# A change to a kernel

A Trainium2 kernel in Tile. Each change is traced through the code before it is run; then its result is given, and at the end why.

## The inputs

From the reference program:

~~~python
D_MODEL = 1024
BATCH = 1
SEQ = 1024
DEPTH = 1
GRID_W = 64
CTX_LEN = 256
EPS = 1e-6
CONV_W = 4
N_BRANCH = 3
S5_WIDTH = D_MODEL // 2
S5_GROUP = 16
S5_GROUPS = S5_WIDTH // S5_GROUP
S5_STATE = 64
M2_HEAD_DIM = 64
M2_INNER = D_MODEL
M2_HEADS = M2_INNER // M2_HEAD_DIM
M2_GROUPS = 4
M2_HPG = M2_HEADS // M2_GROUPS
M2_STATE = 64
M2_CHUNK = 128
M2_CONV_DIM = M2_INNER + 2 * M2_GROUPS * M2_STATE
LRU_WIDTH = D_MODEL // 2
LRU_BLOCKS = 8
LRU_BLOCK = LRU_WIDTH // LRU_BLOCKS
LRU_C = 8.0
N_EXPERTS = 16
CAPACITY = 2
D_EXPERT = D_MODEL
D_IN = S5_WIDTH + M2_INNER + M2_CONV_DIM + 2 * M2_HEADS + 2 * LRU_WIDTH + N_BRANCH * D_MODEL
kernel_name = 'hybrid_s5_ssd_rglru_ecmoe_diffusion'
~~~

The reference program's inputs, by name, type and shape:

~~~text
x: float32 [1, 1024, 1024]
c: float32 [1, 1024]
ctx: float32 [1, 256, 1024]
c_ctx: float32 [1024]
w_mod: float32 [1, 1024, 6144]
b_mod: float32 [1, 6144]
norm1_g: float32 [1, 1024]
norm2_g: float32 [1, 1024]
w_in: float32 [1, 1024, 7200]
s5_lam_re: float32 [1, 2, 32, 64]
s5_lam_im: float32 [1, 2, 32, 64]
s5_log_step: float32 [1, 2, 32]
s5_b_re: float32 [1, 2, 32, 64, 16]
s5_b_im: float32 [1, 2, 32, 64, 16]
s5_c_re: float32 [1, 2, 32, 16, 64]
s5_c_im: float32 [1, 2, 32, 16, 64]
s5_d: float32 [1, 512]
s5_w_glu: float32 [1, 512, 2048]
m2_conv_w: float32 [1, 4, 1536]
m2_conv_b: float32 [1, 1536]
m2_dt_bias: float32 [1, 2, 16]
m2_a_log: float32 [1, 2, 16]
m2_d: float32 [1, 16]
m2_norm_g: float32 [1, 1024]
m2_w_out: float32 [1, 1024, 1024]
lru_conv_w: float32 [1, 4, 512]
lru_conv_b: float32 [1, 512]
lru_w_a: float32 [1, 2, 8, 64, 64]
lru_b_a: float32 [1, 2, 512]
lru_w_x: float32 [1, 2, 8, 64, 64]
lru_b_x: float32 [1, 2, 512]
lru_lam: float32 [1, 2, 512]
lru_w_out: float32 [1, 512, 1024]
w_o: float32 [1, 1024, 1024]
moe_w_router: float32 [1, 1024, 16]
moe_w1: float32 [1, 16, 1024, 1024]
moe_w3: float32 [1, 16, 1024, 1024]
moe_w2: float32 [1, 16, 1024, 1024]
final_norm_g: float32 [1024]
~~~

## The kernel

This version passes the check below. Parts that the changes do not touch are left out, as marked.

~~~python
import math
from contextlib import ExitStack
import concourse.bass as bass
import concourse.tile as tile
from concourse import mybir
from concourse._compat import with_exitstack
F32 = mybir.dt.float32
F32R = mybir.dt.float32r
U32 = mybir.dt.uint32
I32 = mybir.dt.int32
AF = mybir.ActivationFunctionType
ALU = mybir.AluOpType
AX = mybir.AxisListType
PSUM = bass.MemoryType.PSUM
DRAM = bass.MemoryType.DRAM
P = 128
D = 1024
KC = 8
S = 1024
SC = 256
ST = S + SC
EPS = 1e-6
WPRI = 1500
T5B = 7
LHI, LLO = 80.0, -300.0
FMIN = 1.2e-38
NTASK = (3, 3, 2, 3, 3, 3, 3, 2)
NEP = 4
NHI = 4
NMG = 2
GD = (3, 4)
H4 = (1, 5, 10)
RW4 = 2
PCH = 600
FB = 1
LST = (2, 0, 1, 1, 1, 1, 1, 0) * 4
HXP = (1, 4, 7)
HXC = (0, 2, 4, 6)
NER = 8
FJ = 2
NPRE = 0
NSL = 2
LAG = 2
MEN = {mybir.EngineType.DVE, mybir.EngineType.Pool, mybir.EngineType.Activation, mybir.EngineType.PE}
FPL = (0, 2)
EXT = ("ysm", "fg", "ysm", "fg")
GRP = ((2,), (2,), (2,), (2,))
S5B = {"Pm": 1, "Gt": 2, "co": 1, "si": 1, "rho": 1, "M": 2}
TWO_PI = 2.0 * math.pi
INV_2PI = 1.0 / TWO_PI
MAGIC = 1.5 * 2.0 ** 23
RC1 = 6.28125
RC2 = TWO_PI - RC1
OFF_U, OFF_Z, OFF_XBC, OFF_DT, OFF_XL, OFF_GL, OFF_G = 0, 512, 1536, 3072, 3104, 3616, 4128
def dap(t, off, dims):
    return bass.AP(tensor=t.tensor, offset=t.offset + off, ap=[list(d) for d in dims])
@with_exitstack
def backbone(ctx: ExitStack, tc: tile.TileContext, I, out, dbg=None, stop=None):
    nc = tc.nc
    V, A, G, T, Y = nc.vector, nc.scalar, nc.gpsimd, nc.tensor, nc.sync
    def emit(name, t, dt=F32):
        if dbg is None:
            return
        shape = tuple(t.shape)
        o = nc.dram_tensor("dbg_" + name, shape, dt, kind="ExternalOutput").ap()
        Y.dma_start(o, t)
        dbg.append("dbg_" + name)
    cp = ctx.enter_context(tc.tile_pool(name="const", bufs=1))
    dr = ctx.enter_context(tc.tile_pool(name="dram", bufs=1, space=DRAM))
    wstack = ctx.enter_context(ExitStack())
    wp = wstack.enter_context(tc.tile_pool(name="wp", bufs=2, reuse_waits="tile"))
    psstack = ctx.enter_context(ExitStack())
    psp = psstack.enter_context(tc.tile_pool(name="psp", bufs=1, space=PSUM, reuse_waits="tile"))
    bankh = [lambda nm: psp.tile([P, 512], F32, tag="b", name=nm, bufs=5)]
    def bank(name):
        return bankh[0](name)
    def pbank(name):
        return psp.tile([P, 512], F32, tag="pp", name=name, bufs=2)
    ident = cp.tile([P, P], F32, name="ident")
    jp = cp.tile([P, P], F32, name="jp")
    G.iota(jp, pattern=[[1, P]], base=0, channel_multiplier=-1, allow_small_or_imprecise_dtypes=True)
    V.tensor_scalar(ident, jp, 0.0, None, op0=ALU.is_equal)
    mle = cp.tile([P, P], F32, name="mle")
    V.tensor_scalar(mle, jp, 0.0, None, op0=ALU.is_ge)
    mge = cp.tile([P, P], F32, name="mge")
    V.tensor_scalar(mge, jp, 0.0, None, op0=ALU.is_le)
    ones = cp.tile([P, P], F32, name="ones")
    V.memset(ones, 1.0)
    mhalf = cp.tile([P, 1], F32, name="mhalf")
    V.memset(mhalf, -0.5)
    pcols = cp.tile([P, P], F32, name="pcols")
    ccols = cp.tile([P, 64], F32, name="ccols")
    scc = cp.tile([P, KC, 2], F32, name="scc")
    dt = cp.tile([P, 320], F32, name="dt")
    dtb = cp.tile([P, 1], F32, name="dtb")
    PC = {}
    def pc(nm, k):
        return pcols[:, PC[nm] + k:PC[nm] + k + 1]
    def rstd_of(ssq, v, n=1):
        a, c = v[:, 0:n], v[:, n:2 * n]
        V.tensor_scalar(a, ssq, 1.0 / D, EPS, op0=ALU.mult, op1=ALU.add)
        G.tensor_tensor(c, a, mhalf.to_broadcast([P, n]), op=ALU.pow)
        return c
    def load_w(src, ld, col, m, nk, nm):
        with tc.high_priority(offset=WPRI):
            raw = wp.tile([P, nk, m], F32, tag="raw", name="raw_" + nm, bufs=3)
            Y.dma_start(raw, dap(src, col, [[ld, P], [P * ld, nk], [1, m]]))
            hi = wp.tile([P, nk, m], F32R, tag="whi", name="whi_" + nm, bufs=2)
            lo = wp.tile([P, nk, m], F32R, tag="wlo", name="wlo_" + nm, bufs=2)
            A.copy(hi, raw)
            V.tensor_sub(lo, raw, hi.bitcast(F32))
        return hi, lo
    p0x = tc.alloc_tile_pool(name="p0x", bufs=1, reuse_waits="tile", side="right")
    gs = p0x.tile([P, 8, 2], F32, name="gs")
    modT = p0x.tile([P, 16, 2], F32, name="modT")
    xts = [p0x.tile([P, D], F32, name=f"xt{i}") for i in range(10)]
    xh0 = p0x.tile([P, KC, S], F32, name="xh0")
    craw = p0x.tile([P, KC, 2], F32, name="craw")
    prow = p0x.tile([P, P], F32, name="prow")
    crow = p0x.tile([64, P], F32, name="crow")
    ss = p0x.tile([P, 10], F32, name="ss")
    wdt = p0x.tile([P, KC, 32], F32, name="wdt")
    xc0 = p0x.tile([P, KC, SC], F32, name="xc0")
    pre = {}
    def x_load(i):
        Y.dma_start(xts[i], dap(I["x"] if i < 8 else I["ctx"], (i % 8) * P * D, [[D, P], [1, D]]))
    def x_norm(i):
        xt = xts[i]
        jk = p0x.tile([P, D], mybir.dt.bfloat16, tag="jk", name=f"jk{i}", bufs=1)
        A.activation(jk, xt, AF.Square, accum_out=ss[:, i:i + 1])
        v = p0x.tile([P, 2], F32, tag="v", name=f"v{i}", bufs=10)
        V.tensor_scalar(xt, xt, rstd_of(ss[:, i:i + 1], v), None, op0=ALU.mult)
    with tc.high_priority(offset=20000):
        with tc.tile_pool(name="p0", bufs=1, reuse_waits="tile") as p0:
            wms = [p0.tile([P, 2048], F32, name=f"wm{j}") for j in range(KC)]
# ... lines 136 to 179 left out
            mrow = p0x.tile([98, 512], F32, name="mrow")
# ... lines 181 to 191 left out
        hp = hstack.enter_context(tc.tile_pool(name="hp", bufs=1, reuse_waits="tile"))
        hxh = [hp.tile([P, S], F32R, name=f"hxh{k}") for k in range(KC)]
        hxl = [hp.tile([P, S], F32R, name=f"hxl{k}") for k in range(KC)]
        cstack = ExitStack()
        hcp = cstack.enter_context(tc.tile_pool(name="hcp", bufs=1, reuse_waits="tile"))
        hch = [hcp.tile([P, SC], F32R, name=f"hch{k}") for k in range(KC)]
        hcl = [hcp.tile([P, SC], F32R, name=f"hcl{k}") for k in range(KC)]
        def modulate(k, e, src, t, hh, ll, E):
            A.activation(hh, src, AF.Identity, bias=modT[:, k, e:e + 1], scale=gs[:, k, e:e + 1])
            V.tensor_scalar(t, src, gs[:, k, e:e + 1], modT[:, k, e:e + 1], op0=ALU.mult, op1=ALU.add)
            E.tensor_sub(ll, t, hh.bitcast(F32))
# ... lines 203 to 214 left out
        pdt = psp.tile([P, 512], F32, tag="pm", name="pdt", bufs=1)
# ... lines 216 to 235 left out
    def mm3(ps, wh, wl, xh, xl, nk, first=True, last=True):
        for k in range(nk):
            T.matmul(ps, wh(k), xh(k), start=(first and k == 0), stop=False)
            T.matmul(ps, wh(k), xl(k), start=False, stop=False)
            T.matmul(ps, wl(k), xh(k), start=False, stop=(last and k == nk - 1))
    def proj_chunk(w, m, nm, evac, c):
        t0, n, xh, xl, s0 = ((0, 512, hxh, hxl, 0), (512, 512, hxh, hxl, 512), (1024, 256, hch, hcl, 0))[c]
        ps = pbank(f"pj_{nm}_{t0}")
        mm3(ps[:m, :n], lambda k: w[0][:, k, :], lambda k: w[1][:, k, :], lambda k: xh[k][:, s0:s0 + n], lambda k: xl[k][:, s0:s0 + n], KC)
        with tc.high_priority(offset=WPRI):
            evac(ps, t0, n)
    def proj(col, m, joint, nm, evac):
        w = load_w(I["w_in"], 7200, col, m, KC, nm)
        for c in range(3 if joint else 2):
            proj_chunk(w, m, nm, evac, c)
    s5_dram = dr.tile([4, P, S], F32, name="s5_dram")
    xcd = [dr.tile([P, 1283], F32, name=f"xcd{t}") for t in range(4)]
    gld = [dr.tile([P, S], F32, name=f"gld{t}") for t in range(4)]
    xbcd = [dr.tile([P, 2, S], F32, name=f"xbcd{t}") for t in range(4)]
    bcd = [dr.tile([P, 2, S], F32, name=f"bcd{t}") for t in range(4)]
    xed = dr.tile([10, P, 4, 512], F32, name="xed")
    btd = dr.tile([10, P, 256], F32, name="btd")
    szd = [dr.tile([P, 2, S], F32, name=f"szd{t}") for t in range(4)]
    with tc.tile_pool(name="p1", bufs=1, reuse_waits="tile") as p1:
        NT = 19
        lam = p1.tile([P, 2, 32], F32, name="lam")
        pl = bank("pl")
        for e, nm in enumerate(("s5_lam_re", "s5_lam_im")):
            ln = p1.tile([32, 2, 64], F32, tag="ln", name=f"ln{e}", bufs=2)
# ... lines 265 to 267 left out
        step = p1.tile([P, 32], F32, name="step")
# ... lines 269 to 271 left out
        arai = p1.tile([P, 2, 32], F32, name="arai")
        V.tensor_mul(arai, lam, step[:, None, :].to_broadcast([P, 2, 32]))
        a8 = p1.tile([P, 2, 32], F32, name="a8")
        V.tensor_scalar(a8, arai, 8.0, None, op0=ALU.mult)
        nA = p1.tile([P, NT], F32, name="nA")
# ... lines 277 to 284 left out
        nJ = p1.tile([P, 160], F32, name="nJ")
# ... lines 286 to 289 left out
        r8 = p1.tile([P, 32], F32, name="r8")
        A.activation(r8, a8[:, 0], AF.Exp)
        mca = p1.tile([P, 32, 32], F32, name="mca")
        V.tensor_mul(mca, a8[:, 0, :, None].to_broadcast([P, 32, 32]), nJ[:, None, 0:32].to_broadcast([P, 32, 32]))
        A.activation(mca, mca, AF.Exp)
        pidx = p1.tile([64, 4], F32, name="pidx")
        G.iota(pidx[:, 0:1], pattern=[[1, 1]], base=0, channel_multiplier=1, allow_small_or_imprecise_dtypes=True)
        par = p1.tile([64, 2], F32, name="par")
# ... lines 298 to 302 left out
        eye16 = p1.tile([64, 16], F32, name="eye16")
        V.reduce_sum(eye16, ident[0:64, 0:64].rearrange("p (g o) -> p o g", o=16), axis=AX.X)
        d16 = p1.tile([64, 8], F32, name="d16")
        Y.dma_start(d16, dap(I["s5_d"], 0, [[1, 64], [64, 8]]))
        def sincos(ang, tmp, co, si):
            V.tensor_scalar(tmp, ang, INV_2PI, MAGIC, op0=ALU.mult, op1=ALU.add)
            V.tensor_scalar(tmp, tmp, MAGIC, None, op0=ALU.subtract)
            V.scalar_tensor_tensor(ang, tmp, -RC1, ang, op0=ALU.mult, op1=ALU.add)
            V.scalar_tensor_tensor(ang, tmp, -RC2, ang, op0=ALU.mult, op1=ALU.add)
            V.tensor_scalar(ang, ang, -math.pi, math.pi, op0=ALU.max, op1=ALU.min)
            A.activation(si, ang, AF.Sin)
            A.activation(tmp, ang, AF.Sin, scale=0.5)
            A.activation(tmp, tmp, AF.Square)
            V.tensor_scalar(co, tmp, -2.0, 1.0, op0=ALU.mult, op1=ALU.add)
        pw = p1.tile([P, 2, 32, NT], F32, name="pw")
        if True:
            shp = [P, 32, NT]
            q5 = lambda nm, n: p1.tile([P, 640], F32, tag="tt", name=nm, bufs=4)[:, 0:n]
            q4 = lambda nm, n: p1.tile([P, 512], F32, tag="td", name=nm, bufs=5)[:, 0:n]
# ... lines 322 to 347 left out
            cB = p1.tile([P, 3, 32, 16], F32, name="cB")
# ... lines 349 to 362 left out
            Cn = p1.tile([P, 2, 512], F32, name="Cn")
            for e, nm in enumerate(("s5_c_re", "s5_c_im")):
                cb_ = bank(f"cb{e}")
                for b in range(4):
                    ct_ = p1.tile([P, 2, 64], F32, tag="ln", name=f"cld{e}{b}", bufs=2)
# ... lines 368 to 371 left out
        ud = [dr.tile([P, 640], F32, name=f"ud{c}") for c in range(8)]
        yd = [dr.tile([P, 4, P], F32, name=f"yd{c}") for c in range(8)]
        def u_proj(*cts):
            us = [p1.tile([P, 8, 160], F32, tag="ac", name=f"ush{c}", bufs=2) for c in cts]
            def ev_of(u):
                def ev(ps, t0, n):
                    if t0 < S:
                        h = t0 // 512
                        A.copy(u[:, :, 32 + h:160:2], ps.rearrange("p (t w) -> p t w", w=64))
                    else:
                        A.copy(u[:, :, 0:32], ps[:, :n].rearrange("p (c t) -> p t c", t=8))
                return ev
# ... lines 384 to 390 left out
        rd = [dr.tile([64, 240], F32, name=f"rd{h}") for h in range(8)]
        st5 = {}
        def s5_tab(hb):
# ... lines 394 to 396 left out
            t5 = lambda nm, n=640: p1.tile([P, n], F32, tag="tt", name=f"{nm}{hb}", bufs=4)
# ... lines 398 to 400 left out
            co = p1.tile(sh3, F32, tag="co", name=f"co{hb}", bufs=S5B["co"])
            si = p1.tile(sh3, F32, tag="si", name=f"si{hb}", bufs=S5B["si"])
# ... lines 403 to 407 left out
            rho = p1.tile([P, 4, P], F32, tag="rho", name=f"rho{hb}", bufs=S5B["rho"])
# ... lines 409 to 417 left out
            PT = [t5("pta"), t5("ptb")]
# ... lines 419 to 425 left out
            Pm = p1.tile([P, 2, 4, P], F32, tag="Pm", name=f"Pm{hb}", bufs=S5B["Pm"])
# ... lines 427 to 436 left out
            Gt = p1.tile([P, 2, 4, 144], F32, tag="Gt", name=f"Gt{hb}", bufs=S5B["Gt"])
# ... lines 438 to 455 left out
            rsb = p1.tile([64, 240], F32, tag="rsb", name=f"rsb{hb}", bufs=2)
# ... lines 457 to 465 left out
            M = p1.tile([P, 4, P], F32, tag="M", name=f"M{hb}", bufs=S5B["M"])
# ... lines 467 to 469 left out
        def s5_dat(hb):
            ctile, half = divmod(hb, 2)
            t5 = lambda nm, n=512: p1.tile([P, n], F32, tag="td", name=f"{nm}{hb}", bufs=5)
            co, si, rho, Pm, Gt, M = st5.pop(hb)
            U = p1.tile([P, 641], F32, tag="U", name=f"U{hb}", bufs=2)
            G.memset(U[:, 640:641], 0.0)
            Y.dma_start(U[:, 0:640], ud[hb])
            cx = psp.tile([P, 512], F32, tag="pm", name=f"cx{hb}", bufs=1).rearrange("p (e g c) -> p e g c", e=4, g=4)
# ... lines 478 to 480 left out
            fin = p1.tile([P, 2, 4], F32, tag="fin", name=f"fin{hb}", bufs=2)
            ta = p1.tile([P, 2, 4, 32], F32, tag="ta", name=f"ta{hb}", bufs=1)
# ... lines 483 to 500 left out
            W = [t5("wa"), t5("wb")]
# ... lines 502 to 527 left out
            ys = p1.tile([P, 4, P], F32, tag="td", name=f"ys{hb}", bufs=5)
# ... lines 529 to 533 left out
        def conv_proj(col, wcol, bias, nm, func, dst, tok=None):
            xp = p1.tile([P, 1286], F32, tag="xp", name="xp_" + nm, bufs=2)
# ... lines 536 to 538 left out
            def ev(ps, t0, n):
                o = 2 + t0 if t0 < S else 1029
                A.copy(xp[:, o:o + n], ps[:, :n])
            proj(col, P, True, nm, ev)
            ac = p1.tile([P, 1283], F32, tag="ac", name="ac_" + nm, bufs=2)
# ... lines 544 to 554 left out
            for (c0, n) in ((8, 2), (0, 4), (4, 4)):
# ... lines 556 to 559 left out
                ts_ = p1.tile([P, 512], F32, tag="td", name=f"ts_{nm}{c0}", bufs=5)
# ... lines 561 to 566 left out
        def xl_task(t):
            conv_proj(OFF_XL + t * P, lambda k: ccols[:, 48 + 4 * k + t:49 + 4 * k + t], pc("lcb", t), f"xl{t}", None, lambda ac: Y.dma_start(xcd[t], ac))
        def gl_task(t):
            def ev(ps, t0, n):
                gt = p1.tile([P, 512], F32, tag="td", name=f"gt{t}_{t0}", bufs=5)
                A.activation(gt, ps, AF.Gelu_apprx_tanh)
                Y.dma_start(gld[t][:, t0:t0 + n], gt)
            proj(OFF_GL + t * P, P, False, f"gl{t}", ev)
        def xb_store(t, ac):
            if t < 8:
                Y.dma_start(xbcd[t // 2][:, t % 2, :], ac[:, 0:S])
                return
            for gg in range(2):
                for cpy in range(2):
                    Y.dma_start(bcd[2 * (t % 2) + gg][64 * cpy:64 * cpy + 64, (t - 8) // 2, :], ac[64 * gg:64 * gg + 64, 0:S])
        def xb_task(t):
            conv_proj(OFF_XBC + t * P, lambda k: ccols[:, 12 * k + t:12 * k + t + 1], pc("m2cb", t), f"xb{t}", AF.Silu, lambda ac: xb_store(t, ac), t)
# ... lines 584 to 599 left out
    def softplus(x, n, pool, nm):
        t = [pool.tile([P, n], F32, tag=g, name=f"sp{q}_{nm}", bufs=b) for q, (g, b) in enumerate((("mr", 1), ("wm2", 2), ("wm2", 2)))]
        A.activation(t[0], x, AF.Abs)
        A.activation(t[0], t[0], AF.Exp, scale=-1.0)
        V.tensor_scalar(t[1], t[0], 2.0, None, op0=ALU.add)
# ... lines 605 to 610 left out
        V.scalar_tensor_tensor(t[2], t[2], 1.0, t[0], op0=ALU.add, op1=ALU.mult)
        V.tensor_scalar(t[1], x, 0.0, None, op0=ALU.max)
        V.scalar_tensor_tensor(x, t[2], 2.0, t[1], op0=ALU.mult, op1=ALU.add)
    lru_dram = dr.tile([4, P, S], F32, name="lru_dram")
    modd = dr.tile([4, D], F32, name="modd")
    m2_dram = [dr.tile([P, 2, S], F32, name=f"m2_dram{g}") for g in range(4)]
    rowsd = dr.tile([4, 8, 2, 4, P], F32, name="rowsd")
    rbd = dr.tile([1, S], F32, name="rbd")
    gtd = [[dr.tile([P, S], F32, name=f"gtd{b}{d}") for d in range(KC)] for b in range(3)]
    zp = hstack.enter_context(tc.tile_pool(name="zp", bufs=1, reuse_waits="tile"))
    with tc.tile_pool(name="p2", bufs=1, reuse_waits="tile") as p2:
# ... lines 622 to 624 left out
        arow = p2.tile([P, 32], F32, name="arow")
        Y.dma_start(arow, dap(I["m2_a_log"], 0, [[0, P], [1, 32]]))
        A.activation(arow, arow, AF.Exp)
        la = p2.tile(n3, F32, name="la")
# ... lines 629 to 637 left out
        XA = p2.tile(n3, F32, name="XA")
        for d, pp_ in ((0, pA), (1, pB)):
            V.tensor_copy(XA[:, :, d], pp_[:, 0:320].rearrange("p (c d h) -> p c d h", c=10, d=2)[:, :, d])
        XL = p2.tile(n3, F32, name="XL")
        xlf = XL.rearrange("p c d h -> p (c d h)")
        V.tensor_scalar(xlf, dt, FMIN, None, op0=ALU.max)
        A.activation(xlf, xlf, AF.Ln)
        V.tensor_sub(XL, XA, XL)
        lim = p2.tile([P, 2, P], F32, name="lim")
        for d, m in enumerate((mle, mge)):
            V.tensor_scalar(lim[:, d], m, LHI - LLO, LLO, op0=ALU.mult, op1=ALU.add)
        At = p2.tile(n3, F32, name="At")
        V.tensor_copy(At.rearrange("p c d h -> p (c d h)"), pT[:, 0:320])
        dtd = p2.tile(n3, F32, name="dtd")
        V.tensor_sub(dtd, At, XA)
        V.tensor_scalar(dtd, dtd, 0.0, None, op0=ALU.min)
        A.activation(dtd, dtd, AF.Exp)
        V.tensor_mul(dtd, dtd, dtv)
        decS = p2.tile([P, 10, 16], F32, name="decS")
# ... lines 657 to 660 left out
        rw = p2.tile([32, S], F32, tag="Sn", name="rw", bufs=2)
# ... lines 662 to 669 left out
        Dc = p2.tile([P, 8], F32, name="Dc")
        for hh in range(2):
            Y.dma_start(Dc[64 * hh:64 * hh + 64, :], dap(I["m2_d"], hh, [[0, 64], [2, 8]]))
        ssum = p2.tile([P, S], F32, name="ssum")
        cf = lambda k: (8, 9)[k] if k < 2 else k - 2
        cb = lambda k: (9, 8)[k] if k < 2 else 9 - k
        def states():
            Sp = None
            v16 = lambda t: t.rearrange("p (h e) -> p h e", h=16)
            for k in range(9):
                st = [bank(f"st{k}_{q}") for q in range(2)]
                for d, c in ((0, cf(k)), (1, cb(k))):
                    xk = p2.tile([P, 1283], F32, tag="xk", name=f"xk{k}{d}", bufs=3)
                    Y.dma_start(xk[:, 0:D].rearrange("p (g e) -> p g e", g=4), xed[c][:, :, 0:256])
                    Y.dma_start(xk[:, D:D + 256], btd[c])
                    xd = p2.tile([P, D], F32, tag="xd", name=f"xd{k}{d}", bufs=2)
# ... lines 686 to 689 left out
                Sn = p2.tile([P, D], F32, tag="Sn", name=f"Sn{k}", bufs=2)
# ... lines 691 to 702 left out
        def z_task(t):
            def ev(ps, t0, n):
                zt = zp.tile([P, 512], F32, tag="zt", name=f"zt{t}{t0}", bufs=3)
                A.activation(zt, ps, AF.Tanh, scale=0.5)
                V.scalar_tensor_tensor(zt, zt, 1.0, ps, op0=ALU.add, op1=ALU.mult)
                Y.dma_start(szd[t // 2][:, t % 2, t0:t0 + n], zt)
            proj(OFF_Z + t * P, P, False, f"z{t}", ev)
        def gate_task(b, d):
            def ev(ps, t0, n):
                zt = zp.tile([P, 512], F32, tag="zt", name=f"gz{b}{d}{t0}", bufs=3)
                A.activation(zt, ps, AF.Tanh, scale=0.5)
                Y.dma_start(gtd[b][d][:, t0:t0 + n], zt)
            proj(OFF_G + b * D + d * P, P, False, f"gt{b}{d}", ev)
        yps = {}
        def chunk(g, c):
            q0 = c * P
            xe = p2.tile([P, 512], F32, tag="xe", name=f"xe{g}{c}", bufs=3)
            Y.dma_start(xe, xed[c][:, g, :])
            bc_ = p2.tile([P, 2, P], F32, tag="bc", name=f"bc{g}{c}", bufs=3)
            Y.dma_start(bc_, bcd[g][:, :, q0:q0 + P])
            Bc, Cd = bc_[0:64, 0, :], bc_[:, 1, :]
            rowb = p2.tile([P, 2, 4, P], F32, tag="rowb", name=f"rowb{g}{c}", bufs=3)
            Y.dma_start(rowb.rearrange("p d h q -> p (d h q)"), dap(rowsd, (8 * g + c) * 8 * P, [[0, P], [1, 8 * P]]))
            dec = p2.tile([P, 4, P], F32, tag="dec", name=f"dec{g}{c}", bufs=2)
# ... lines 727 to 747 left out
            if c % 4 == 3:
                cs = slice((c // 4) * 512, (c // 4 + 1) * 512)
                xq = p2.tile([P, 2, 512], F32, tag="xq", name=f"xq{g}{c}", bufs=1)
                Y.dma_start(xq, xbcd[g][:, :, cs])
                zq = p2.tile([P, 2, 512], F32, tag="zq", name=f"zq{g}{c}", bufs=1)
# ... lines 753 to 766 left out
        lsp = p2.tile([P, 8], F32, name="lsp")
        V.tensor_scalar(lsp, pcols[:, PC["llam"]:PC["llam"] + 8], -1.0, None, op0=ALU.mult)
        softplus(lsp, 8, p2, "l")
        lsc = p2.tile([P, 3, 8], F32, name="lsc")
        for q, f in enumerate((-4.0, 4.0, -8.0)):
            V.tensor_scalar(lsc[:, q], lsp, f, None, op0=ALU.mult)
        lbh = p2.tile([P, 2, 8], F32, name="lbh")
        for e, nm in enumerate(("lba", "lbx")):
            V.tensor_scalar(lbh[:, e], pcols[:, PC[nm]:PC[nm] + 8], 0.5, None, op0=ALU.mult)
        SQE = math.sqrt(EPS)
        def lru_tile(t):
            lt = lambda nm: p2.tile([P, 1283], F32, tag="xk" if nm in ("lr", "li", "la") else nm, name=f"{nm}{t}", bufs=3 if nm in ("lr", "li", "la") else 1)
            xc = lt("lxc")
            Y.dma_start(xc, xcd[t])
            lw = p2.tile([P, 2, 2, P], F32, tag="lw", name=f"lw{t}", bufs=1)
# ... lines 782 to 786 left out
            lwh, lwl = (p2.tile([P, 2, 2, P], F32R, tag=g, name=f"{g}{t}", bufs=1) for g in ("lwh", "lwl"))
            A.copy(lwh, lw)
            G.tensor_sub(lwl, lw, lwh.bitcast(F32))
            xh_, xl_ = (p2.tile([P, S], F32R, tag="Sn", name=f"lx{g}{t}", bufs=2) for g in "hl")
            xe_ = p2.tile([P, 2, SC], F32R, tag="lxe", name=f"lxe{t}", bufs=1)
# ... lines 792 to 796 left out
            for d in range(2):
# ... lines 798 to 817 left out
                if d == 0:
                    V.tensor_tensor_scan(q[:, 1027:1283], a[:, 1027:1283], ig[:, 1027:1283], 0.0, op0=ALU.mult, op1=ALU.add)
                    hs = p2.tile([P, S], F32, tag="xd", name=f"lh{t}", bufs=2)
# ... lines 821 to 844 left out
        rv = p2.tile([P, 24], F32, name="rv")
        V.tensor_copy(rv[:, 16:24], prb[:, 0:8])
        T.transpose(prb[0:8, P:2 * P], rstd_of(rv[:, 16:24], rv, 8), ident)
        rt = p2.tile([8, P], F32, name="rt")
        V.tensor_copy(rt, prb[0:8, P:2 * P])
        Y.dma_start(dap(rbd, 0, [[P, 8], [1, P]]), rt)
        for b in range(3):
            for d in range(KC):
                gate_task(b, d)
    if dbg is not None:
        [emit(f"m2{g}", m2_dram[g]) for g in range(4)]; emit("rbc", rbd)
    if stop == "p2":
        hstack.close()
        return
    mgd = [dr.tile([P, S], F32, name=f"mgd{d}") for d in range(KC)]
    bp = tc.alloc_tile_pool(name="bp", bufs=1, reuse_waits="tile", side="right")
    mp = tc.alloc_tile_pool(name="mp", bufs=1, reuse_waits="tile", side="right")
    p3c = tc.alloc_tile_pool(name="p3c", bufs=1, reuse_waits="tile", side="right")
    mst = lambda nm: mp.tile([P, S], F32R, tag="ms", name=nm, bufs=16)
    bcm2 = bp.tile([P, D], F32, tag="bcm", name="bc_m2", bufs=1)
    er1 = bp.tile([P, D], F32, tag="er1", name="r_wo0", bufs=1)
    m2h = bp.tile([P, 8], F32, name="m2h")
    whi0 = [p3c.tile([P, 12, P], F32R, tag="whi", name="whi_f", bufs=2)]
    mg0 = [p3c.tile([P, S], F32, tag="mg", name="mg_f", bufs=NMG)]
    raw0 = [p3c.tile([P, 12, P], F32, tag="raw", name="raw_f", bufs=2)]
    hstack.close()
    wstack.close()
    with tc.tile_pool(name="p3b", bufs=1, reuse_waits="tile") as p3b:
        def load_p3(parts, nm):
            n = sum(p[3] for p in parts)
            with tc.high_priority(offset=WPRI):
                hi = whi0.pop() if whi0 else p3c.tile([P, 12, P], F32R, tag="whi", name=f"whi_{nm}", bufs=2)
                raw = raw0.pop() if raw0 else p3c.tile([P, 12, P], F32, tag="raw", name=f"raw_{nm}", bufs=2)
                lo = wl0.pop() if wl0 else p3b.tile([P, 12, P], F32R, tag="wlo", name=f"wlo_{nm}", bufs=2)
                at = 0
                for src, ld, col, nk in parts:
                    Y.dma_start(raw[:, at:at + nk], dap(src, col, [[ld, P], [P * ld, nk], [1, P]]))
                    at += nk
                A.copy(hi[:, 0:n], raw[:, 0:n])
                V.tensor_sub(lo[:, 0:n], raw[:, 0:n], hi[:, 0:n].bitcast(F32))
            return hi, lo
        ym = []
        rbc = p3b.tile([P, S], F32, name="rbc3")
        V.tensor_scalar(m2h, pcols[:, PC["m2g"]:PC["m2g"] + 8], 0.5, None, op0=ALU.mult)
        def load_y(ab, src, nm, scale=None):
# ... lines 890 to 894 left out
            if nm[0] == "s":
# ... lines 896 to 898 left out
                V.tensor_sub(nv(b), rv, nv(a.bitcast(F32)))
                return a, b
            A.copy(a, raw)
            V.tensor_sub(b, raw, a.bitcast(F32))
            return a, b
        def mmy(ps, w, o, y, sl):
            mm3(ps, lambda k: w[0][:, o + k, :], lambda k: w[1][:, o + k, :], lambda k: y[k][0][:, sl], lambda k: y[k][1][:, sl], len(y))
        def half(nm):
            return sg0.pop() if sg0 else p3b.tile([P, 512], F32, tag="sg", name=nm, bufs=3)
        gtile = lambda nm: gt0.pop() if gt0 else p3b.tile([P, 2, 512], F32, tag="gt", name=nm, bufs=2)
        mgtile = lambda nm: mg0.pop() if mg0 else p3c.tile([P, S], F32, tag="mg", name=nm, bufs=NMG)
# ... lines 910 to 912 left out
        mr0 = [p3b.tile([P, 512], F32, tag="mr", name="mr_f", bufs=1)]
        wl0 = [p3b.tile([P, 12, P], F32R, tag="wlo", name="wlo_f", bufs=2)]
        mq = {}
        mparts = [(q, j) for q in range(4) for j in range(KC)]
        def mod_part(q, j):
            wm = p3b.tile([P, D], F32, tag="ym", name=f"wm{q}{j}", bufs=16)
# ... lines 919 to 926 left out
            pm = psp.tile([P, 512], F32, tag="pm", name=f"pm2_{q}", bufs=1)
            for n in range(2):
                T.matmul(pm[32 * n:32 * n + 1, :], ones[:, 0:1], mq[q][:, n * 512:(n + 1) * 512], start=True, stop=True)
            for n in range(2):
                r = slice(32 * n, 32 * n + 1)
                mr = mr0.pop() if mr0 else p3b.tile([P, 512], F32, tag="mr", name=f"mr{q}{n}", bufs=1)
# ... lines 933 to 935 left out
        if True:
# ... lines 937 to 940 left out
            for d in range(KC):
# ... lines 942 to 962 left out
                ym.append(tuple(p3b.tile([P, S], F32R, tag="ym", name=f"y{e}_m{d}", bufs=16) for e in ("hi", "lo")))
                load_y(ym[d], m2_dram[d // 2][:, d % 2, :], f"m{d}", m2h[:, d:d + 1])
        wr = bp.tile([P, KC, 16], F32, name="wr")
        Y.dma_start(wr, dap(I["moe_w_router"], 0, [[16, P], [16 * P, KC], [1, 16]]))
        mcol = bp.tile([P, 3, KC], F32, name="mcol")
        for q, src in enumerate((dap(modd, D, [[1, P], [P, KC]]), dap(modd, 2 * D, [[1, P], [P, KC]]), dap(I["norm2_g"], 0, [[1, P], [P, KC]]))):
            Y.dma_start(mcol[:, q], src)
        wm3 = bp.tile([P, 16], F32, name="wm3")
        cst = bp.tile([P, 16], F32, name="cst")
# ... lines 972 to 976 left out
        ms = [[mst(f"ms{i}{e}").rearrange("p (k c) -> p k c", k=KC) for e in "hl"] for i in range(8)]
        for d in range(KC):
# ... lines 979 to 981 left out
            gt = p3b.tile([P, S], F32, tag="gt", name=f"gtm{d}", bufs=2)
# ... lines 983 to 991 left out
            for i in range(8):
# ... lines 993 to 995 left out
                V.scalar_tensor_tensor(b[:, d], mi, 0.5, a[:, d].bitcast(F32), op0=ALU.mult, op1=ALU.subtract)
            if dbg is not None:
                emit(f"merged{d}", mg)
    p3c.release()
    if dbg is not None:
        emit("lru", lru_dram)
    accd = dr.tile([S, D], F32, name="accd")
    h2d = dr.tile([S, D], F32, name="h2d")
    estack = ExitStack()
    ep = estack.enter_context(tc.tile_pool(name="ep", bufs=1, reuse_waits="tile", side="right"))
    rp = estack.enter_context(tc.tile_pool(name="rp", bufs=1, reuse_waits="tile", side="right"))
    tstack = ExitStack()
    tp = tc.alloc_tile_pool(name="tp", bufs=1, reuse_waits="tile", side="right")
    tstack.callback(tp.release)
    NG = len(GRP)
    slot = [(q, h, k) for q, g in enumerate(GRP) for h, n in enumerate(g) for k in range(n)]
    last = [sum(map(sum, GRP[:q + 1])) - 1 for q in range(NG)]
    first = [[sum(map(sum, GRP[:q])) + sum(GRP[q][:h]) for h in range(len(GRP[q]))] for q in range(NG)]
    rows = [32 * len(g) - 16 for g in GRP]
    wid = [max(g) * P for g in GRP]
    aff = [[tp.tile([rows[q], wid[q]], F32, name=f"aff{q}"), tp.tile([max(rows), max(wid)], F32, tag="affb", name=f"afb{q}", bufs=2)[0:rows[q], 0:wid[q]]] for q in range(NG)]
    for q in range(NG):
        if rows[q] > 16:
            G.memset(aff[q][0], -1.0)
    tv = [tp.tile([rows[q], P], F32, name=f"tv{q}") for q in range(NG)]
    tu = tp.tile([max(rows), P], U32, name="tu")
    tf = [tp.tile([rows[q], P], F32, name=f"tf{q}") for q in range(NG)]
    lv = [t[0:16, :] for t in (mle, mge)]
    li = [dt[0:16, q * P:(q + 1) * P] for q in range(2)]
    cq = [jp[0:16, :], pcols[0:16, :], tp.tile([16, P], F32, name="cq")]
    def top(q):
        n = rows[q]
        for r in range(16):
            sl = slice(8 * r, 8 * r + 8)
            a, b = aff[q][r % 2], aff[q][1 - r % 2]
            V.max(tv[q][:, sl], a)
            if r < 15:
                V.match_replace(b, tv[q][:, sl], a, -1.0)
            V.max_index(tu[0:n, sl], tv[q][:, sl], a)
        V.tensor_copy(tf[q], tu[0:n])
# ... lines 1036 to 1050 left out
    def meet(va, ia, vb, ib, vo, io_):
        ge = cq[0]
        V.tensor_tensor(ge, va, vb[:, ::-1], op=ALU.is_ge)
        V.tensor_max(vo, va, vb[:, ::-1])
        V.tensor_sub(io_, ia, ib[:, ::-1])
        V.tensor_mul(io_, io_, ge)
        V.tensor_add(io_, io_, ib[:, ::-1])
# ... lines 1058 to 1079 left out
    def group(q):
        for h, (v_, i_) in enumerate(parts(q)):
            if run[0] is None:
                run[0] = (v_, i_)
                continue
            meet(*run[0], v_, i_, lv[0], li[0])
            run[0] = (lv[0], li[0]) if q == NG - 1 and h == len(GRP[q]) - 1 else resort(G)
    with tc.tile_pool(name="p4", bufs=1, reuse_waits="tile") as p4:
        bc = {}
        bc["m4"] = tp.tile([P, D], F32, name="bc_m4")
        rest = [p4.tile([P, D], F32, tag="h2T", name=f"r_wo{5 + q}", bufs=2) for q in range(2)] + [p4.tile([P, D], F32, tag="h2", name="r_wo7", bufs=2)]
        xrs = [p4.tile([P, D], F32, tag="xr", name="xr0", bufs=2)]
        g2 = p4.tile([P, D], F32, tag="raw4", name="g2", bufs=RW4)
        hl4 = [p4.tile([P, D], F32R, tag="hl4", name=f"wo{q}", bufs=16) for q in range(16)]
        wo = [[hl4[a], hl4[b]] for a, b in ((5, 15), (8, 11), (4, 14), (1, 9), (0, 6), (7, 12), (3, 13), (2, 10))]
        with tc.high_priority(offset=WPRI):
            Y.dma_start(bcm2, dap(modd, 0, [[0, P], [1, D]]))
            raws = {0: er1, **{5 + q: t for q, t in enumerate(rest)}}
            for k in (0, 5, 4, 1, 2, 3, 6, 7):
                if k not in raws:
                    raws[k] = ep.tile([P, D], F32, tag="er0", name=f"r_wo{k}", bufs=NEP)
                Y.dma_start(raws[k], dap(I["w_o"], k * P * D, [[D, P], [1, D]]))
                G.tensor_mul(raws[k], raws[k], bcm2)
            for k in range(KC):
                A.copy(wo[k][0], raws[k])
                V.tensor_sub(wo[k][1], raws[k], wo[k][0].bitcast(F32))
            xis = []
            for i in range(2):
                xis.append(p4.tile([P, D], F32, tag="raw4", name=f"xi{i}", bufs=RW4))
                Y.dma_start(xis[i], dap(I["x"], i * P * D, [[D, P], [1, D]]))
        bc["m3"] = bp.tile([P, D], F32, tag="bcm", name="bc_m3", bufs=1)
        for nm, r in (("m3", 1), ("m4", 2)):
# ... lines 1112 to 1115 left out
        def consts_mm():
            pcs = bank("pcs")
            T.matmul(pcs[:, 0:16], ones, wm3, start=True, stop=True)
            V.tensor_copy(cst, pcs[:, 0:16])
        def s_begin(i):
            xr = xrs[0] if i == 0 else p4.tile([P, D], F32, tag="xr", name=f"xr{i}", bufs=2)
            if i < 2:
                xi = xis[i]
            else:
                xi = p4.tile([P, D], F32, tag="raw4", name=f"xi{i}", bufs=RW4)
                Y.dma_start(xi, dap(I["x"], i * P * D, [[D, P], [1, D]]))
            st4[i] = dict(xr=xr, xi=xi, v=p4.tile([P, 6], F32, tag="v4", name=f"v4{i}", bufs=2), ps=[pbank(f"wo{i}{n}") for n in range(2)])
        def s_add(i, n):
            t, sl = st4[i], slice(n * 512, (n + 1) * 512)
            if n == 0:
                t["h2"] = p4.tile([P, D], F32, tag="h2", name=f"h2{i}", bufs=2)
# ... lines 1132 to 1140 left out
        def s_tr(i, n):
            t = st4[i]
            with tc.high_priority(offset=PCH):
                if n == 0:
                    t["xT"] = p4.tile([P, D], F32, tag="h2T", name=f"xT{i}", bufs=2)
                tb = bank(f"h2t{i}{n}")
                for q in range(4):
                    k = 4 * n + q
                    T.transpose(tb[:, q * P:(q + 1) * P], t["xr"][:, k * P:(k + 1) * P], ident)
                A.copy(t["xT"][:, n * 512:(n + 1) * 512], tb)
        def s_lg(i):
            t = st4[i]
            with tc.high_priority(offset=PCH):
# ... lines 1154 to 1156 left out
                t["sm"] = sm = p4.tile([P, 20], F32, tag="sm", name=f"sm{i}", bufs=2)
# ... lines 1158 to 1163 left out
        def s_end(i):
            t = st4.pop(i)
            q, h, k = slot[i]
            with tc.high_priority(offset=PCH):
                lt = t["lg"][32 * h:32 * h + 16, P:2 * P]
                T.matmul(lt, t["sm"][:, 0:16], ident, start=True, stop=True)
                V.tensor_copy(aff[q][0][32 * h:32 * h + 16, k * P:(k + 1) * P], lt)
            h2 = t["h2"]
            A.activation(h2, t["xr"], AF.Copy, scale=t["rs"])
            G.tensor_mul(h2, h2, bc["m4"])
            G.tensor_add(h2, h2, bc["m3"])
            Y.dma_start(h2d[i * P:(i + 1) * P, :], h2)
            if i == last[q]:
                top(q)
                if rows[q] == 16 or i == 7:
                    group(q)
        def wmm(i, n, k):
            sl = slice(n * 512, (n + 1) * 512)
            for q, (a, b) in enumerate(((0, 0), (0, 1), (1, 0))):
                T.matmul(st4[i]["ps"][n], ms[i][a][:, k], wo[k][b][:, sl], start=(k == 0 and q == 0), stop=(k == KC - 1 and q == 2))
# ... lines 1184 to 1214 left out
    idx = rp.tile([P, 16], I32, name="idx")
    idxf = rp.tile([P, 16], F32, name="idxf")
    wtT = rp.tile([P, 16], F32, name="wtT")
# ... lines 1218 to 1226 left out
    with tc.tile_pool(name="p5", bufs=1, reuse_waits="tile") as p5:
        m5 = bp.tile([P, D], F32, tag="bcm", name="m5", bufs=1)
# ... lines 1229 to 1231 left out
        def raw_tile(nm):
            w, nr = wn[0], 1 + NEP + 16 + NER
            wn[0] += 1
            if nr <= w < nr + len(EXT):
                return p5.tile([P, D], F32, tag=EXT[w - nr], name=nm, bufs=2)
            r = (w if w < nr else w - len(EXT)) % nr
            pool, tag, bufs = (ep, "er0", NEP) if r < NEP else (bp, "er1", 1) if r == NEP else (mp, "ms", 16) if r < NEP + 17 else (p5, "eraw", NER)
            return pool.tile([P, D], F32, tag=tag, name=nm, bufs=bufs)
        def wload(nm, e, j):
            raw = raw_tile(f"er_{nm}{e}_{j}")
            Y.dma_start(raw, dap(I["moe_" + nm], e * D * D + j * D, [[KC * D, P], [1, D]]))
            a = p5.tile([P, D], F32R, tag="ehi", name=f"eh_{nm}{e}_{j}", bufs=NHI)
            b = p5.tile([P, D], F32R, tag="elo", name=f"el_{nm}{e}_{j}", bufs=NHI)
            A.copy(a, raw)
            V.tensor_sub(b, raw, a.bitcast(F32))
            return a, b
        xsb, tbs, tsp, h1s, h3s, hids, pys = {}, {}, {}, {}, {}, {}, {}
        def gather(e):
            xsb[e] = p5.tile([P, D], F32, tag="xs", name=f"xs{e}", bufs=2)
            G.indirect_dma_start(out=xsb[e], out_offset=None, in_=h2d[:, :],
                                 in_offset=bass.IndirectOffsetOnAxis(ap=idx[:, e:e + 1], axis=0))
        def turn(nm, e, n):
            src = (xsb if nm == "x" else hids)[e]
            sv = src.rearrange("s (p j) -> s j p", j=KC)
            tb = tbs[nm, e, n] = bank(f"tb_{nm}{e}{n}")
            for q in range(4):
                T.transpose(tb[:, q * P:(q + 1) * P], sv[:, 4 * n + q, :], ident)
        def split(nm, e, n):
            if n == 0:
                tsp[nm, e] = [p5.tile([P, KC, P], F32R, tag=t, name=f"{t}_{nm}{e}", bufs=2) for t in ("thi", "tlo")]
            a, b = tsp[nm, e]
            tv = tbs.pop((nm, e, n)).rearrange("p (q s) -> p q s", q=4)
            A.copy(a[:, 4 * n:4 * n + 4], tv)
            V.tensor_sub(b[:, 4 * n:4 * n + 4], tv, a[:, 4 * n:4 * n + 4].bitcast(F32))
        def silu(e, n):
            if n == 0:
                hids[e] = p5.tile([P, D], F32, tag="hid", name=f"hid{e}", bufs=2)
            A.activation(hids[e][:, n * 512:(n + 1) * 512], h1s[e][n], AF.Silu)
        def gated(e, n):
            sl = slice(n * 512, (n + 1) * 512)
            V.tensor_mul(hids[e][:, sl], hids[e][:, sl], h3s[e][n])
        def scaled(e, n):
            if n == 0:
                yss[e] = p5.tile([P, D], F32, tag="ysm", name=f"ysm{e}", bufs=2)
            sl = slice(n * 512, (n + 1) * 512)
            V.scalar_tensor_tensor(yss[e][:, sl], pys[e][n], wtT[:, e:e + 1], m5[:, sl], op0=ALU.mult, op1=ALU.mult)
            if n == 1 and e < 14:
                G.indirect_dma_start(out=accd[:, :], out_offset=bass.IndirectOffsetOnAxis(ap=idx[:, e:e + 1], axis=0),
                                     in_=yss[e], in_offset=None, compute_op=ALU.add)
        def last_consts():
            t = [p5.tile([P, D], F32, tag="fg", name=n, bufs=2) for n in ("io_t", "fg")]
            G.iota(t[0], pattern=[[1, S]], base=0, channel_multiplier=0, allow_small_or_imprecise_dtypes=True)
            Y.dma_start(t[1], dap(I["final_norm_g"], 0, [[0, P], [1, D]]))
            return t
        yss = {}
        psstack.close()
        psp5 = tc.alloc_tile_pool(name="psp5", bufs=1, space=PSUM, reuse_waits="tile")
        bankh[0] = lambda nm: psp5.tile([P, 512], F32, tag="tb", name=nm, bufs=2)
# ... lines 1290 to 1297 left out
        def plan(s_, f, *args):
            todo.setdefault(max(s_, 0), []).append((f, args))
# ... lines 1300 to 1316 left out
        with tc.manual_schedule(engines={mybir.EngineType.DVE, mybir.EngineType.Activation, mybir.EngineType.PE}):
# ... lines 1318 to 1323 left out
            for s_, (nm, e, j) in enumerate(slots):
# ... lines 1325 to 1330 left out
                if j == 0:
                    tag = {"w1": "h1", "w3": "h3", "w2": "py" if e < 15 else "h1"}[nm]
                    ps = [psp5.tile([P, 512], F32, tag=tag, name=f"{tag}_{nm}{e}{n}", bufs=2) for n in range(2)]
# ... lines 1334 to 1342 left out
        def sel_of(e):
            sel = p5.tile([P, S], F32R, tag="xs", name=f"sel{e}", bufs=2)
            V.tensor_scalar(sel, io_t, idxf[:, e:e + 1], None, op0=ALU.is_equal)
            return sel
        def hi_y(e, ys, ta, tb, n):
            hi, lo = (p5.tile([P, D], F32R, tag=t, name=f"ys{t}{e}", bufs=n) for t in (ta, tb))
            for n in range(2):
                A.copy(hi[:, n * 512:(n + 1) * 512], ys[:, n * 512:(n + 1) * 512])
            return hi, lo
        def lo_y(ys, hi, lo):
            for n in range(2):
                V.tensor_sub(lo[:, n * 512:(n + 1) * 512], ys[:, n * 512:(n + 1) * 512], hi[:, n * 512:(n + 1) * 512].bitcast(F32))
        sels = [sel_of(14), sel_of(15)]
        fps, rss, jks = {}, {}, {}
        def f_load():
            for i in range(8):
                t = mp.tile([P, D], F32, tag="ms", name=f"fx{i}", bufs=16)
                Y.dma_start(t, accd[i * P:(i + 1) * P, :])
                xs_.append(t)
        def f_mm(i, q):
            sel, hi, lo = ysp[q]
            if i not in fps:
                fps[i] = [psp5.tile([P, 512], F32, tag=("py", "h3", "tb")[i % 3], name=f"fp{i}{n}", bufs=2) for n in range(2)]
            for n in range(2):
                sl = slice(n * 512, (n + 1) * 512)
                if q == 0 and i < NPRE:
                    T.matmul(fps[i][n], ident, xs_[i][:, sl], start=True, stop=False)
                T.matmul(fps[i][n], sel[:, i * P:(i + 1) * P], hi[:, sl], start=(q == 0 and i >= NPRE), stop=False)
                T.matmul(fps[i][n], sel[:, i * P:(i + 1) * P], lo[:, sl], start=False, stop=(q == 1))
        def f_add(i):
            t = xs_[i]
            v = rss[i] = p5.tile([P, 5], F32, tag="v5", name=f"v5{i}", bufs=8)
            jk = p5.tile([P, D], F32, tag="hid", name=f"jk5{i}", bufs=2)
# ... lines 1376 to 1384 left out
        def f_out(i):
            t, rs = xs_[i], rss[i]
            if i < NPRE:
                for n in range(2):
                    sl = slice(n * 512, (n + 1) * 512)
                    V.scalar_tensor_tensor(t[:, sl], fps[i][n], rs, fg[:, sl], op0=ALU.mult, op1=ALU.mult)
            elif i in FPL:
                A.activation(t, t, AF.Copy, scale=rs)
                G.tensor_mul(t, t, fg)
            else:
                V.scalar_tensor_tensor(t, t, rs, fg, op0=ALU.mult, op1=ALU.mult)
            Y.dma_start(dap(out, i * P * D, [[D, P], [1, D]]), t)
        with tc.manual_schedule(engines=MEN):
# ... lines 1398 to 1407 left out
            for s in range(8 + LAG):
# ... lines 1409 to 1415 left out
                if s >= LAG:
                    f_out(s - LAG)
        psp5.release()
    estack.close()
    mp.release()
    bp.release()
_INS = ['x', 'c', 'ctx', 'c_ctx', 'w_mod', 'b_mod', 'norm1_g', 'norm2_g', 'w_in', 's5_lam_re', 's5_lam_im', 's5_log_step', 's5_b_re', 's5_b_im', 's5_c_re', 's5_c_im', 's5_d', 's5_w_glu', 'm2_conv_w', 'm2_conv_b', 'm2_dt_bias', 'm2_a_log', 'm2_d', 'm2_norm_g', 'm2_w_out', 'lru_conv_w', 'lru_conv_b', 'lru_w_a', 'lru_b_a', 'lru_w_x', 'lru_b_x', 'lru_lam', 'lru_w_out', 'w_o', 'moe_w_router', 'moe_w1', 'moe_w3', 'moe_w2', 'final_norm_g']
def build(inputs, dbg=None, stop=None):
    import numpy as np
    import concourse.bacc as bacc
    nc = bacc.Bacc("TRN2", target_bir_lowering=False, num_devices=1)
    arrays, I = {}, {}
    for name in _INS:
        a = np.ascontiguousarray(inputs[name])
        arrays[f"in_{name}_dram"] = a
        I[name] = nc.dram_tensor(f"in_{name}_dram", a.shape, mybir.dt.from_np(a.dtype), kind="ExternalInput").ap()
    out = nc.dram_tensor("out_0_dram", (1, S, D), F32, kind="ExternalOutput").ap()
    with tile.TileContext(nc, schedule_with_timeline_sim=True) as tc:
        backbone(tc, I, out, dbg=dbg, stop=stop)
    return nc, arrays
def kernel(**inputs):
    from concourse.bass_utils import run_bass_kernel_spmd
    nc, arrays = build(inputs)
    r = run_bass_kernel_spmd(nc, [arrays], core_ids=[0])
    return r.results[0]["out_0_dram"]
~~~

## The check

Each version is built for the chip and then run in the instruction-level simulator with its race detector on. The run must end, and the outputs must be finite and agree with the reference within bounds. A version can fail by a data race, a semaphore race, a deadlock, NaN or inf, wrong values, a read of memory that it has not written, or a refusal by the build. The simulator fills memory that was never written with NaN and refuses most reads of bytes that still belong to an earlier tile. Tile gives a tile its slot at its first write; tiles of one tag take their slots in the order in which the code first writes them, while other ready work may be reordered; a deadlock over slots is found when the kernel is built. The race detector takes semaphore waits and drains, with what follows from them, as order. Queue order serves between TensorE's matmuls and transposes, except in the row-tile case below; on another engine it does not order a compute instruction's write after an earlier compute instruction's read, whatever the distance. It also counts as data races, when nothing orders them, two engines on one PSUM bank and 32-partition quadrant, reads included; two matmuls from different row tiles of one tiling mode into one bank and quadrant; and two Pool instructions in which different Q7 cores both read or both write the same 16 partitions, the cores being counted from each operand's start partition. A wait on an engine's compute instruction covers its earlier compute instructions. Most reads of SBUF or PSUM bytes last written under another tensor's name are refused, padding included.

## Change 1, to the kernel above

~~~diff
--- before.py
+++ after.py
@@ -859,22 +859,23 @@
     mgd = [dr.tile([P, S], F32, name=f"mgd{d}") for d in range(KC)]
     bp = tc.alloc_tile_pool(name="bp", bufs=1, reuse_waits="tile", side="right")
     mp = tc.alloc_tile_pool(name="mp", bufs=1, reuse_waits="tile", side="right")
+    p3d = tc.alloc_tile_pool(name="p3d", bufs=1, reuse_waits="tile", side="right")
     p3c = tc.alloc_tile_pool(name="p3c", bufs=1, reuse_waits="tile", side="right")
+    rawt = lambda nm: p3d.tile([P, 12, P], F32, tag="raw", name=nm, bufs=2)
+    rawd = lambda nm: rawt(nm)[:, 0:KC].rearrange("p k c -> p (k c)")
+    mgd_ = lambda nm: p3d.tile([P, S], F32, tag="mg", name=nm, bufs=NMG)
     mst = lambda nm: mp.tile([P, S], F32R, tag="ms", name=nm, bufs=16)
     bcm2 = bp.tile([P, D], F32, tag="bcm", name="bc_m2", bufs=1)
     er1 = bp.tile([P, D], F32, tag="er1", name="r_wo0", bufs=1)
     m2h = bp.tile([P, 8], F32, name="m2h")
-    whi0 = [p3c.tile([P, 12, P], F32R, tag="whi", name="whi_f", bufs=2)]
-    mg0 = [p3c.tile([P, S], F32, tag="mg", name="mg_f", bufs=NMG)]
-    raw0 = [p3c.tile([P, 12, P], F32, tag="raw", name="raw_f", bufs=2)]
     hstack.close()
     wstack.close()
     with tc.tile_pool(name="p3b", bufs=1, reuse_waits="tile") as p3b:
         def load_p3(parts, nm):
             n = sum(p[3] for p in parts)
             with tc.high_priority(offset=WPRI):
-                hi = whi0.pop() if whi0 else p3c.tile([P, 12, P], F32R, tag="whi", name=f"whi_{nm}", bufs=2)
-                raw = raw0.pop() if raw0 else p3c.tile([P, 12, P], F32, tag="raw", name=f"raw_{nm}", bufs=2)
+                hi = p3c.tile([P, 12, P], F32R, tag="whi", name=f"whi_{nm}", bufs=2)
+                raw = rawt(f"raw_{nm}")
                 lo = wl0.pop() if wl0 else p3b.tile([P, 12, P], F32R, tag="wlo", name=f"wlo_{nm}", bufs=2)
                 at = 0
                 for src, ld, col, nk in parts:
@@ -906,7 +907,7 @@
         def half(nm):
             return sg0.pop() if sg0 else p3b.tile([P, 512], F32, tag="sg", name=nm, bufs=3)
         gtile = lambda nm: gt0.pop() if gt0 else p3b.tile([P, 2, 512], F32, tag="gt", name=nm, bufs=2)
-        mgtile = lambda nm: mg0.pop() if mg0 else p3c.tile([P, S], F32, tag="mg", name=nm, bufs=NMG)
+        mgtile = lambda nm: p3d.tile([P, S], F32, tag="mg", name=nm, bufs=NMG)
         gt0, sg0 = [], []
         gt0.append(gtile("gtf"))
         sg0.append(half("sgf"))
@@ -1002,7 +1003,6 @@
     accd = dr.tile([S, D], F32, name="accd")
     h2d = dr.tile([S, D], F32, name="h2d")
     estack = ExitStack()
-    ep = estack.enter_context(tc.tile_pool(name="ep", bufs=1, reuse_waits="tile", side="right"))
     rp = estack.enter_context(tc.tile_pool(name="rp", bufs=1, reuse_waits="tile", side="right"))
     tstack = ExitStack()
     tp = tc.alloc_tile_pool(name="tp", bufs=1, reuse_waits="tile", side="right")
@@ -1087,17 +1087,15 @@
     with tc.tile_pool(name="p4", bufs=1, reuse_waits="tile") as p4:
         bc = {}
         bc["m4"] = tp.tile([P, D], F32, name="bc_m4")
-        rest = [p4.tile([P, D], F32, tag="h2T", name=f"r_wo{5 + q}", bufs=2) for q in range(2)] + [p4.tile([P, D], F32, tag="h2", name="r_wo7", bufs=2)]
+        rest = [p4.tile([P, D], F32, tag="h2T", name=f"r_wo{3 + 2 * q}", bufs=2) for q in range(2)] + [p4.tile([P, D], F32, tag="h2", name=f"r_wo{6 + q}", bufs=2) for q in range(2)]
         xrs = [p4.tile([P, D], F32, tag="xr", name="xr0", bufs=2)]
         g2 = p4.tile([P, D], F32, tag="raw4", name="g2", bufs=RW4)
         hl4 = [p4.tile([P, D], F32R, tag="hl4", name=f"wo{q}", bufs=16) for q in range(16)]
         wo = [[hl4[a], hl4[b]] for a, b in ((5, 15), (8, 11), (4, 14), (1, 9), (0, 6), (7, 12), (3, 13), (2, 10))]
         with tc.high_priority(offset=WPRI):
             Y.dma_start(bcm2, dap(modd, 0, [[0, P], [1, D]]))
-            raws = {0: er1, **{5 + q: t for q, t in enumerate(rest)}}
-            for k in (0, 5, 4, 1, 2, 3, 6, 7):
-                if k not in raws:
-                    raws[k] = ep.tile([P, D], F32, tag="er0", name=f"r_wo{k}", bufs=NEP)
+            raws = {0: er1, 1: rawd("r_wo1"), 2: rawd("r_wo2"), 3: rest[0], 4: mgd_("r_wo4"), 5: rest[1], 6: rest[2], 7: rest[3]}
+            for k in (0, 3, 1, 2, 4, 5, 6, 7):
                 Y.dma_start(raws[k], dap(I["w_o"], k * P * D, [[D, P], [1, D]]))
                 G.tensor_mul(raws[k], raws[k], bcm2)
             for k in range(KC):
@@ -1235,7 +1233,9 @@
             if nr <= w < nr + len(EXT):
                 return p5.tile([P, D], F32, tag=EXT[w - nr], name=nm, bufs=2)
             r = (w if w < nr else w - len(EXT)) % nr
-            pool, tag, bufs = (ep, "er0", NEP) if r < NEP else (bp, "er1", 1) if r == NEP else (mp, "ms", 16) if r < NEP + 17 else (p5, "eraw", NER)
+            if r < NEP:
+                return (rawd if r < 2 else mgd_)(nm)
+            pool, tag, bufs = (bp, "er1", 1) if r == NEP else (mp, "ms", 16) if r < NEP + 17 else (p5, "eraw", NER)
             return pool.tile([P, D], F32, tag=tag, name=nm, bufs=bufs)
         def wload(nm, e, j):
             raw = raw_tile(f"er_{nm}{e}_{j}")
@@ -1417,6 +1417,7 @@
                     f_out(s - LAG)
         psp5.release()
     estack.close()
+    p3d.release()
     mp.release()
     bp.release()
 _INS = ['x', 'c', 'ctx', 'c_ctx', 'w_mod', 'b_mod', 'norm1_g', 'norm2_g', 'w_in', 's5_lam_re', 's5_lam_im', 's5_log_step', 's5_b_re', 's5_b_im', 's5_c_re', 's5_c_im', 's5_d', 's5_w_glu', 'm2_conv_w', 'm2_conv_b', 'm2_dt_bias', 'm2_a_log', 'm2_d', 'm2_norm_g', 'm2_w_out', 'lru_conv_w', 'lru_conv_b', 'lru_w_a', 'lru_b_a', 'lru_w_x', 'lru_b_x', 'lru_lam', 'lru_w_out', 'w_o', 'moe_w_router', 'moe_w1', 'moe_w3', 'moe_w2', 'final_norm_g']
~~~

### Trace

1. The diff, hunk by hunk.
 - A new right-side pool `p3d` is opened between `mp` and `p3c`. Lambdas `rawt`, `rawd` (tag "raw", [P,12,P], 2 slots) and `mgd_` (tag "mg", [P,S], `NMG`=2 slots) are added; `whi0`, `mg0` and `raw0` go.
 - `load_p3` takes `hi` from `p3c` and `raw` from `p3d`.
 - `mgtile` takes "mg" from `p3d`.
 - Pool `ep` (tag "er0", `NEP`=4 slots of 4096 B) goes.
 - `rest` becomes four tiles (h2T: r_wo3, r_wo5; h2: r_wo6, r_wo7). `raws` maps 1 and 2 to "raw" slots and 4 to an "mg" slot; the loop order becomes (0,3,1,2,4,5,6,7).
 - `raw_tile` uses `rawd` for r<2 and `mgd_` for r = 2, 3.
 - `p3d.release()` comes after `estack.close()`.

2. Pool order. The right stack is `bp`, `mp`, `p3d`, `p3c`. `p3c.release()` comes after the p3b block, then `rp` and `tp` are opened. At the end `estack.close()` drops `rp`, then `p3d`, `mp` and `bp` go. Last in, first out holds. `rp` and `tp` now start above `p3d`.

3. The w_o raws: does any slot wait on itself? Tag "raw": r_wo1 and r_wo2 are written after the last `load_p3` raws, whose readers are `A.copy(hi[:, 0:n], raw[:, 0:n])` and the `V.tensor_sub`; neither depends on w_o. Tag "mg": r_wo4 takes the slot of an `mg` from the d loop, read by the merge into `ms`, again earlier work. Tags h2T and h2: four tiles fill two slots each, in the order 3, 5 and 6, 7, which is both creation and write order. Their readers are `A.copy(wo[k][0], raws[k])` and the sub, all before `xT` and later `h2` tiles need a slot. No cycle appears.

4. Shapes and bytes read. `rawt(nm)[:, 0:KC].rearrange("p k c -> p (k c)")` is 8·128 = 1024 contiguous columns, so [P,D]. The DMA writes all 1024 and the multiply, copy and subtract read those same 1024. Columns 1024 to 1535 of the slot stay unread. `G.tensor_mul(raws[k], raws[k], bcm2)` has SBUF operands on Pool, which is legal. r_wo0 in `er1` and the `bcm2` load are unchanged.

5. `raw_tile`, first trips: nr = 1+4+16+8 = 29. w=0, 1 use "raw" slots, 2 and 3 "mg", 4 er1, 5..20 ms, 21..28 eraw, 29..32 EXT, and w=33 gives r = 29 % 29 = 0, back to "raw". Each revisit waits for the copy and subtract of the earlier load, so the rotation is the former one with other homes. The two-slot "raw" tag gets r = 0, 1 only, and "mg" r = 2, 3.

6. Space in the p3 stage. `p3c` was whi 2·6144 + mg 2·4096 + raw 2·6144 = 32768 B. It is now 12288 B, with `p3d` at 12288+8192 = 20480 B. The sum is the same, so this stage does not grow.

7. Space later. `ep` cost 4·4096 = 16384 B; `p3d` stays open for 20480 B. That is 4096 B more per partition in p4 and p5. Does p4 hold it? Taking RW4 = 2:
 - p4: h2T 2 + h2 2 + xr 2 + raw4 2 + hl4 16 = 24 tiles = 98304; v4 2·32 and sm 2·96 = 256.
 - cp: six [P,P] tiles (ident, jp, mle, mge, ones, pcols) 3072 + mhalf 32 + ccols 256 + scc 64 + dt 1280 + dtb 32 = 4736.
 - bp: bcm 4096 + er1 4096 + m2h 32 + wr 512 + mcol 96 + wm3 64 + cst 64 = 8960.
 - mp: 16·4096 = 65536.
 - tp: aff 2048, affb 1024, tv 2048, tu 512, tf 2048, cq 512, bc_m4 4096 = 12288.
 - rp: 3·64 = 192.
 - p3d: 20480.

 The total is 210752 B. The Trainium skill's SBUF page gives 224 KiB active less 16 KiB of descriptor scratch per partition, 208 KiB = 212992 B. So p4 fits by 2240 B, on printed tiles alone.

8. Does p5 hold it? Its tags, each 4096 B a slot: xs 2, ehi 4, elo 4, thi 2, tlo 2, hid 2, ysm 2, fg 2, eraw 8 = 28 slots = 114688 B; v5 is [P,5], 20 B padded to 32, times 8 = 256. p5 is 114944 B. `m5` reuses "bcm". `tp` must already be released here: with its 12288 B the earlier version would not have fitted.

 Before: cp 4736 + bp 8960 + mp 65536 + ep 16384 + rp 192 + p5 114944 = 210752 B, leaving about 2,100 B. That agrees with the code passing.

 After: 210752 − 16384 + 20480 = 214848 B. The limit is about 208 KiB (about 212,800 B), so the excess is about 2,000 B.

9. Could any printed line close that gap? `NER`, `NHI` and the p5 bufs are untouched, and so are `mp` and `bp`. `p3d.release()` comes only after p5 has closed, and `raw_tile` needs `p3d` inside p5. The "raw" slots keep their 6144 B, sized by `load_p3`'s [P,12,P] tiles, though p5 uses only 4096 B of each; 2·2048 B are dead there, exactly the growth. The left-out lines can only add tiles to the sum, not remove any. Those lines (1218-1226, 1229-1231 and others) are not guessed at.

10. Weighing. Ordering, slot rotation and written bytes raise nothing on the printed lines. The SBUF total in p5 exceeds the usable size by about 2,000 B on every schedule, and this is met while the kernel is built, before any simulation. What remains uncertain is only the exact usable size, given as about 208 KiB; the old total lying just under it supports the figure. The forecast is a refusal for lack of space when p5 is placed.

Verdict before the run: the build refuses it (chance of passing: 15 in 100).

### Result

The version was refused by the build.

~~~text
ValueError: Not enough space for pool "p4" with 96.25 kb per partition, max_allocated=0 in MemoryType.SB. There was 95.28125 kb per partition left
  Pool allocated at kernel.py:1087
  line 1439, in kernel: nc, arrays = build(inputs)
  line 1435, in build: backbone(tc, I, out, dbg=dbg, stop=stop)
~~~

## Trying a fix

The message says p4 asks 96.25 kb (98560 B, step 7's sum) and 95.28125 kb (97568 B) is left, 992 B short. Step 7 left 100800 B on printed tiles alone; the other 3232 B are likely left-out tiles or reserve. The change replaced `ep`, 4·4096 = 16384 B, by `p3d`, which holds two 4096 B "mg" slots and two "raw" slots of 6144 B, because `rawt` is [P,12,P]: 20480 B, and open through p5 as well. Both stages need the 4096 B back. Shrinking p4 alone would leave step 8's p5 excess. Keeping eight row blocks of "raw" in `p3d` and the other four in `p3c`, which is released before p4, returns exactly that. A part may cross block eight, so the loads are cut there.

~~~diff
--- before.py
+++ after.py
@@ -862,6 +862,6 @@
     p3d = tc.alloc_tile_pool(name="p3d", bufs=1, reuse_waits="tile", side="right")
     p3c = tc.alloc_tile_pool(name="p3c", bufs=1, reuse_waits="tile", side="right")
-    rawt = lambda nm: p3d.tile([P, 12, P], F32, tag="raw", name=nm, bufs=2)
-    rawd = lambda nm: rawt(nm)[:, 0:KC].rearrange("p k c -> p (k c)")
+    rawt = lambda nm: p3d.tile([P, KC, P], F32, tag="raw", name=nm, bufs=2)
+    rawd = lambda nm: rawt(nm).rearrange("p k c -> p (k c)")
     mgd_ = lambda nm: p3d.tile([P, S], F32, tag="mg", name=nm, bufs=NMG)
     mst = lambda nm: mp.tile([P, S], F32R, tag="ms", name=nm, bufs=16)
@@ -876,12 +876,18 @@
             with tc.high_priority(offset=WPRI):
                 hi = p3c.tile([P, 12, P], F32R, tag="whi", name=f"whi_{nm}", bufs=2)
-                raw = rawt(f"raw_{nm}")
+                raw = [(rawt(f"raw_{nm}"), 0, min(n, KC))]
+                if n > KC:
+                    raw.append((p3c.tile([P, 12 - KC, P], F32, tag="rawx", name=f"rawx_{nm}", bufs=2), KC, n))
                 lo = wl0.pop() if wl0 else p3b.tile([P, 12, P], F32R, tag="wlo", name=f"wlo_{nm}", bufs=2)
                 at = 0
                 for src, ld, col, nk in parts:
-                    Y.dma_start(raw[:, at:at + nk], dap(src, col, [[ld, P], [P * ld, nk], [1, P]]))
+                    for r, a, b in raw:
+                        s, e = max(at, a), min(at + nk, b)
+                        if s < e:
+                            Y.dma_start(r[:, s - a:e - a], dap(src, col + (s - at) * P * ld, [[ld, P], [P * ld, e - s], [1, P]]))
                     at += nk
-                A.copy(hi[:, 0:n], raw[:, 0:n])
-                V.tensor_sub(lo[:, 0:n], raw[:, 0:n], hi[:, 0:n].bitcast(F32))
+                for r, a, b in raw:
+                    A.copy(hi[:, a:b], r[:, 0:b - a])
+                    V.tensor_sub(lo[:, a:b], r[:, 0:b - a], hi[:, a:b].bitcast(F32))
             return hi, lo
         ym = []
~~~

`p3d` becomes 8192 + 8192 = 16384 B, the size of the old `ep`, so p4 has 101664 B for its 98560 B and p5 has its former room. `p3c` becomes 12288 + 4096 = 16384 B, so the p3 stage keeps 32768 B. Every block up to n is still loaded, copied and subtracted once. Remaining risks are a left-out use of the removed names and a slot deadlock from the new homes; neither shows in the printed lines. Chance of passing: 85 in 100.

The patched version passed the check.

The run confirms that the patched version builds and passes; it was not run on a chip. The patch cures the fault, keeping the merged pool, at the price of copies and subtracts cut at block eight. "the other 3232 B are likely left-out tiles or reserve" is a guess and false for all but 160 B: 3072 B are printed `aff` and "affb" tiles. "Both stages need the 4096 B back" overstates: p4 needed 992 B, p5's excess was untested.

## Why change 1 failed

The rule comes from the message: a pool must fit, whole, into what the pools still open beside it leave.

Before the change, `p3c.release()` closed the 6144 B slots before `p4` was placed, and `ep` brought slots of only 4096 B. That left `p4` a slack of 3104 B, which a growth of 4096 B exceeds.

The slack was smaller than step 7's sum implies because of printed tiles in `tp`. `name=f"aff{q}"` without a tag gives each of four tiles its own 1024 B, 4096 B in all, and the two "affb" slots take 2048 B more. `tp` is therefore 15360 B on printed tiles. Only 160 B of what is occupied then remain unexplained.

On a chip. The build refuses this version, so no program exists and nothing reaches a chip.

The trace in hindsight. The forecast of a refusal was right, but it was placed in the wrong pool. Steps 6 and 7 found the growth, and step 7's size for p4 is exact.

Step 7 is false in "aff 2048, affb 1024": it counts half of each, so `tp` is 15360 B, not 12288. Hence "p4 fits by 2240 B" is false too.

Step 10's "this is met while the kernel is built" holds, but its "when p5 is placed" is false: `p4` is refused first. Step 8's p5 excess of about 2,000 B was never tested, and its early release of `tp` was inferred. The patched version returns the whole growth, so it does not test that excess either.

To carry over. When a change merges a short-lived pool into one that stays open, re-add every later pool in bytes, counting each untagged tile with its own name and each slot of a tag, and test the earliest pool as carefully as the latest.
